# A change to a kernel

A Trainium2 kernel in raw Bass. Each change is traced through the code before it is run; then its result is given, and at the end why.

## The inputs

From the reference program:

~~~python
D_MODEL = 1024
BATCH = 1
SEQ = 256
DEPTH = 2
RET_HEADS = 8
RET_DK = 64
RET_DV = D_MODEL // RET_HEADS
RET_CHUNK = 128
RET_ROPE_BASE = 10000.0
ATT_HD = 64
ATT_HEADS = D_MODEL // ATT_HD
ATT_KV_HEADS = 4
WINDOW = 128
ATT_BLOCK = 128
ROPE_DIMS = ATT_HD // 4
ROPE_THETA = 500000.0
PEER_HEADS = 8
PEER_NKEYS = 128
PEER_EXPERTS = PEER_NKEYS * PEER_NKEYS
PEER_QDIM = 256
PEER_TOPK = 16
PEER_CHUNK = 128
EPS = 1e-6
NEG_INF = -1e30
kernel_name = "hybrid_retention_swa_peer_adaln"
_drawn_inputs = setup_inputs
def setup_inputs(seed: int = 0) -> dict:
    key = jax.random.key(seed)
    ks = jax.random.split(key, 18)
    D = D_MODEL
    in_w = 2 * RET_HEADS * RET_DK + 2 * RET_HEADS * RET_DV + ATT_HEADS * ATT_HD + 2 * ATT_KV_HEADS * ATT_HD + 2 * D
    nrm = jax.random.normal
    x = nrm(ks[0], (BATCH, SEQ, D), jnp.float32)
    c = nrm(ks[1], (BATCH, D), jnp.float32)
    positions = (jnp.arange(SEQ, dtype=jnp.int32)[None, :]
                 + jax.random.randint(ks[2], (BATCH, 1), 0, 1024, dtype=jnp.int32))
    ada_w = nrm(ks[3], (DEPTH, D, 6 * D), jnp.float32) * (0.2 * D ** -0.5)
    ada_b = nrm(ks[4], (DEPTH, 6 * D), jnp.float32) * 0.1
    norm1_g = 1.0 + 0.05 * nrm(ks[5], (DEPTH, D), jnp.float32)
    norm2_g = 1.0 + 0.05 * nrm(ks[6], (DEPTH, D), jnp.float32)
    w_in = nrm(ks[7], (DEPTH, D, in_w), jnp.float32) * D ** -0.5
    ret_gn_g = 1.0 + 0.05 * nrm(ks[8], (DEPTH, RET_HEADS * RET_DV), jnp.float32)
    sinks = 0.5 * nrm(ks[9], (DEPTH, ATT_HEADS), jnp.float32)
    w_out = nrm(ks[10], (DEPTH, D, D), jnp.float32) * D ** -0.5
    peer_wq = nrm(ks[11], (DEPTH, D, PEER_HEADS * PEER_QDIM), jnp.float32) * D ** -0.5
    peer_k1 = nrm(ks[12], (DEPTH, PEER_HEADS, PEER_NKEYS, PEER_QDIM // 2), jnp.float32) * (PEER_QDIM // 2) ** -0.5
    peer_k2 = nrm(ks[13], (DEPTH, PEER_HEADS, PEER_NKEYS, PEER_QDIM // 2), jnp.float32) * (PEER_QDIM // 2) ** -0.5
    peer_u = nrm(ks[14], (DEPTH, PEER_EXPERTS, D), jnp.float32) * D ** -0.5
    peer_v = nrm(ks[15], (DEPTH, PEER_EXPERTS, D), jnp.float32) * PEER_HEADS ** -0.5
    final_g = 1.0 + 0.05 * nrm(ks[16], (D,), jnp.float32)
    return {"x": x, "c": c, "positions": positions, "ada_w": ada_w, "ada_b": ada_b,
            "norm1_g": norm1_g, "norm2_g": norm2_g, "w_in": w_in, "ret_gn_g": ret_gn_g,
            "sinks": sinks, "w_out": w_out, "peer_wq": peer_wq, "peer_k1": peer_k1,
            "peer_k2": peer_k2, "peer_u": peer_u, "peer_v": peer_v, "final_g": final_g}
def setup_inputs(seed=0):
    import zlib
    import numpy as np
    out = dict(_drawn_inputs(seed))
    spreads = {}
    factors = {'norm1_g': 5.647, 'norm2_g': 5.557, 'ret_gn_g': 8.0, 'sinks': 32.762}
    for name, (base, spread) in spreads.items():
        noise = np.random.default_rng([zlib.crc32(name.encode()), seed]).standard_normal(out[name].shape)
        drawn = base * np.exp(spread * noise) if base else spread * noise
        out[name] = __import__('jax').numpy.asarray(drawn.astype(out[name].dtype))
    for name, factor in factors.items():
        out[name] = (out[name] * factor).astype(out[name].dtype)
    return out
~~~

## The kernel

This version passes the check below. Parts that the changes do not touch are left out, as marked.

~~~python
from contextlib import ExitStack
import concourse.bass as bass
import concourse.mybir as mybir
import numpy as np
F32 = mybir.dt.float32
F32R = mybir.dt.float32r
F16 = mybir.dt.float16
I32 = mybir.dt.int32
U32 = mybir.dt.uint32
ALU = mybir.AluOpType
ACT = mybir.ActivationFunctionType
AX_X = mybir.AxisListType.X
ds = bass.ds
P = 128
D = 1024
SEQ = 256
DEPTH = 2
EPS = 1e-6
KC = D // P
TB = SEQ // P
RH, RDK, RDV = 8, 64, 128
# ... lines 22 to 25 left out
PH, NKEYS, TOPK = 8, 128, 16
UNITS = TB * PH
# ... lines 28 to 30 left out
N_WIN = 52
N_ROT = 9
GA_RAW = 41
N_WOUT, N_WQ, N_U, N_V = KC, 2 * PH, NKEYS, NKEYS
# ... lines 35 to 37 left out
B_U = B_WQ + N_WQ
B_V = B_U + N_U
N_TOKEN = C_AQ - C_RV + C_GB - C_AV
E_WIN = N_WIN - N_TOKEN
E_WQ, E_U, E_ALL = E_WIN, E_WIN + N_WQ, E_WIN + N_WQ + N_U
N_BLOCKS = B_V + N_V
RING = 4
LONG = 16
N_MOD = 6 * KC
SH1, SC1, G1, SH2, SC2, G2 = range(0, N_MOD, KC)
MOD_FIRST = 2 * KC
MOD_GROUP = 4
MOD_V = G2
# ... lines 51 to 57 left out
N_GATE = SEQ // BATCH
POOL_TOK, ACT_TOK = 3, 4
GATE_SCALE = 1024.0
N_SPARSE = 32
SPARSE_LAYERS = (1,)
N_PICK = PH * TOPK
SP_GROUPS = P // N_SPARSE
SP_STEPS = N_PICK // SP_GROUPS
SP_SLOTS = 4
# ... lines 67 to 74 stand in the diff
W_PT0 = W_DS
W_HF = W_DS + RH * DW
W_SQ = W_HF + KC * SEQ
W_JUNK = W_SQ
W_ROT = W_SQ + 1024
W_DECAY = W_SQ + KC * SEQ
W_S0 = W_DECAY
W_PT1 = W_DECAY
W_TRIG = W_DECAY + RH * DW
# ... lines 84 to 86 left out
W_S1 = W_VTOK + TB * VW
# ... lines 88 to 99 left out
N_PROD = N_U - M_PROD
# ... lines 101 to 111 left out
    return PH * half + 2 * pair + one, 2 * pair + half
def sparse(l):
    return l in SPARSE_LAYERS
def dense_tokens(l):
    return SEQ - N_SPARSE if sparse(l) else SEQ
def n_gate(l):
    return dense_tokens(l) // BATCH
def gates_before(l):
    return sum(n_gate(a) for a in range(l))
# ... lines 121 to 129 stand in the diff
K_ALL = K_SEL + N_SPARSE
V_N1, V_N2, V_GN, V_FIN = 0, 16, 32, 48
V_ADAB = 56
V_SINK = V_ADAB + DEPTH * N_MOD
V_C = V_SINK + DEPTH * AH
V_ALL = V_C + KC
TWO_PI_1 = 6.28125
TWO_PI_2 = float(np.float32(2 * np.pi - 6.28125))
TWO_PI_3 = float(np.float32(2 * np.pi - 6.28125 - np.float64(np.float32(2 * np.pi - 6.28125))))
# ... lines 139 to 144 left out
class Steps:
    def __init__(self, eng, sem):
        self.eng, self.sem, self.n, self.shift = eng, sem, 0, 0
# ... lines 148 to 151 left out
    def wait(self, value=None):
        self.eng.wait_ge(self.sem, self.n + self.shift if value is None else value)
    def link(self, ins):
        self.done(ins)
        self.wait()
    def loop(self, count, per, body, first=0):
        start = self.n
        with self.eng.Fori(first, count) as i:
            self.shift = (i - first) * per if per else 0
            body(i)
            assert self.n - start == per, (self.n - start, per)
        self.n, self.shift = start + (count - first) * per, 0
def build(nc, x, c, positions, consts, decay, mask, vectors, ada, win, wout, wq, keys, u, v, u_rows, out):
    ctx = ExitStack()
    with ctx:
        def sb(name, shape, dt=F32):
            return ctx.enter_context(nc.sbuf_tensor(name, shape, dt))
        def sem(name):
            return ctx.enter_context(nc.semaphore(name))
        big = sb("big", [P, NKEYS * SEQ])
        xT = sb("xT", [P, KC, SEQ])
        h_both = sb("h_both", [P, 2, KC, SEQ], F32R)
        h_hi, h_lo = h_both[:, 0], h_both[:, 1]
# ... lines 175 to 182 stand in the diff
        mod_ring1 = hot2[:].rearrange("p s b n -> p s (b n)")
        con = sb("con", [P, K_ALL])
        vec = sb("vec", [P, V_ALL])
        mod = sb("mod", [P, DEPTH, N_MOD])
        alpha = sb("alpha", [P, KC])
        rt = sb("rt", [P, 3, SEQ])
        mod_sum = sb("mod_sum", [P, 2 * MOD_GROUP])
        small = sb("small", [P, 2, 4, AH])
        moment = sb("moment", [P, 4, TB * RH])
        acted = sb("acted", [P, 2, SEQ])
        iota16 = sb("iota16", [P, NKEYS], F16)
        row16 = sb("row16", [P, SEQ], F16)
        neg = sb("neg", [P, N_GATE, ACT_TOK])
        cond_t = sb("cond_t", [P, KC])
        spare = sb("spare", [P, 2 * N_PICK + 3 * SP_STEPS])
        ident_r = sb("ident_r", [P, P], F32R)
        ps = ctx.enter_context(nc.psum_tensor("ps", [P, 8, 512], F32))
# ... lines 200 to 202 left out
        sel = con[:, K_SEL:K_SEL + N_SPARSE]
        picked = spare[:, 0:2 * N_PICK].rearrange("p (a k) -> p a k", a=2)
        spread = spare[:, 2 * N_PICK:2 * N_PICK + 2 * SP_STEPS].rearrange("p (a k) -> p a k", a=2)
        dots = spare[:, 2 * N_PICK + 2 * SP_STEPS:]
        h_tok = cond
        def words(at, *shape):
            n = int(np.prod(shape))
            ap = big[:, at:at + n]
# ... lines 211 to 220 left out
        vtok = words(W_VTOK, TB, VW)
# ... lines 222 to 225 left out
        ro_tok = words(W_HF, TB * RH, RDV)
# ... lines 227 to 240 left out
        mixed = words(0, D)
# ... lines 242 to 250 left out
        hi_ready, lo_ready, block_done, out_taken = map(sem, ("hi_ready", "lo_ready", "block_done", "out_taken"))
        small_in, vec_in, x_in, c_in, pos_in = map(sem, ("small_in", "vec_in", "x_in", "c_in", "pos_in"))
        act_step, vec_step, unit_step = map(sem, ("act_step", "vec_step", "unit_step"))
        sig_c, cond_ready, angles, trig_made, trig_out, trig_in = map(sem, (
# ... lines 255 to 262 left out
        x_ready, sq_ready, ssq_ready, root_ready, scaled_x, hhi_ready, h_ready = map(sem, (
            "x_ready", "sq_ready", "ssq_ready", "root_ready", "scaled_x", "hhi_ready", "h_ready"))
        wide_copied = sem("wide_copied")
        swap_in = [sem(f"swap_in{s}") for s in range(2)]
        sin_done, rotated, v_copied = map(sem, ("sin_done", "rotated", "v_copied"))
        ret_scored, ret_decayed, ret_out, ret_copied = map(sem, ("ret_scored", "ret_decayed", "ret_out", "ret_copied"))
        gn_shift = sem("gn_shift")
        gn_mean, gn_sq, gn_std, gn_normed, gn_turned, gn_scaled, gates_in = map(sem, (
            "gn_mean", "gn_sq", "gn_std", "gn_normed", "gn_turned", "gn_scaled", "gates_in"))
        att_taken, mix_done = map(sem, ("att_taken", "mix_done"))
        att_scored, att_max, att_exp, att_prob, att_turned, att_copied, att_out = map(sem, (
            "att_scored", "att_max", "att_exp", "att_prob", "att_turned", "att_copied", "att_out"))
        att_masked = sem("att_masked")
        merged, mhi_ready, mlo_ready = map(sem, ("merged", "mhi_ready", "mlo_ready"))
        score_ready, score_copied = map(sem, ("score_ready", "score_copied"))
        shifted, exped, gates_ready, choice_turned, choices_ready = map(sem, (
            "shifted", "exped", "gates_ready", "choice_turned", "choices_ready"))
        hot1_ready, hot2_pool, hot2_act, hot2_dve, gate_mat, gate_used = map(sem, (
# ... lines 281 to 287 stand in the diff
        tok_spread = sem("tok_spread")
        row_in = [sem(f"row_in{a}") for a in range(SP_SLOTS)]
        result, stored = map(sem, ("result", "stored"))
# ... lines 291 to 296 stand in the diff
            def load(src, i, j, base, l):
                n = base + RING * i + j
                ge(sp, lo_ready, n - RING + 1)
                sp.dma_start(raw[:, j, :], src(l, RING * i + j)).then_inc(raw_in[j], 16)
            ada_all = ada.rearrange("l n p d -> (l n) p d")
            def mod_load(n, s, used):
                ge(sp, mod_used, used)
                sp.dma_start(mod_ring1[:, s, :], ada_all[n]).then_inc(mod_in1[s], 16)
            def swap(l, g):
                c, half = (2 * g, RDK // 2) if g < 4 else (C_AQ + 2 * (g - 4), AHD // 8)
                ge(sp, rotated, N_ROT * l + g - 1)
                sp.wait_ge(out_taken, l * EV + evicted(c + 1) + 1)
                for at in (0, half, RDK, RDK + half):
                    to = at + half if at % RDK == 0 else at - half
                    sp.dma_start(rot_tmp[to:to + half, g % 2], pj[at:at + half, c:c + 2, :]).then_inc(swap_in[g % 2], 16)
            def mods_first(g, which):
                for a in range(2):
                    n = (SH1, SC1)[which] + 2 * g + a
                    s = MOD_GROUP * g + 2 * which + a
                    by_pe = which and g >= PE_GROUP
# ... lines 317 to 322 left out
            sp.dma_start(xT[:], x).then_inc(x_in, 16)
            for which in range(2):
                mods_first(0, which)
            mods_first(2, 1)
            for which in range(2):
                mods_first(1, which)
# ... lines 329 to 338 left out
            srcs = [(N_WIN, lambda l, m: win[l, m]), (N_WOUT, lambda l, m: wout[l, m]),
                    (N_WQ, lambda l, m: wq[l, m]), (N_U, lambda l, m: u[l, m]), (N_V, lambda l, m: v[l, m])]
            for l in range(DEPTH):
                base = l * N_BLOCKS
                for q, (count, src) in enumerate(srcs):
                    first = 0
# ... lines 345 to 348 left out
                    if q == 0:
                        if l:
                            for j in range(RING):
                                load(src, 0, j, base, l)
                            sp.wait_ge(block_done, l * N_BLOCKS)
# ... lines 354 to 366 left out
                        first = N_WIN // RING
                    if q == 1:
# ... lines 369 to 371 left out
                        first = N_WOUT // RING
                    if q == 4 and l + 1 < DEPTH:
# ... lines 374 to 386 left out
                        first = n_both
                    if q == 3 and sparse(l):
# ... lines 389 to 392 left out
                        for g in range(SP_GROUPS - 1):
                            sp.dma_start(h_tok[N_SPARSE * g:N_SPARSE * (g + 1), :], h_tok[P - N_SPARSE:P, :]).then_inc(tok_spread, 16)
# ... lines 395 to 398 left out
                        for g in range(SP_GROUPS):
                            sp.dma_start(spread[N_SPARSE * g:N_SPARSE * (g + 1)],
                                         picked[P - N_SPARSE:P, :, SP_STEPS * g:SP_STEPS * (g + 1)]).then_inc(picks_spread, 16)
                        first = SPREAD_AT
# ... lines 403 to 406 left out
                    if q == 1:
                        sp.wait_ge(att_out, TB * (l + 1))
# ... lines 409 to 442 left out
        def _(act):
            st = Steps(act, act_step)
            def round_hi(n, j):
                act.wait_ge(raw_in[j], (n - j) * (16 // RING) + 16)
                ge(act, block_done, n - 1)
                nc.scalar.copy(w_hi[:, j % 2, :], raw[:, j, :]).then_inc(hi_ready, 1)
            def take(n, dst, func, j):
                act.wait_ge(block_done, n + 1)
                nc.scalar.activation(dst, bank(E[j % 2])[:, 0:SEQ], func).then_inc(out_taken, 1)
# ... lines 452 to 458 left out
            def squares(q):
                if q == 0:
                    root_table()
                for k in range(KC):
# ... lines 463 to 465 left out
                    else:
                        act.wait_ge(x_ready, KC * (q - 1) + k + 1)
                    nc.scalar.activation(sq[:, k, :], xT[:, k, :], ACT.Square).then_inc(sq_ready, 1)
# ... lines 469 to 485 left out
            for l in range(DEPTH):
                norm(2 * l, SH1, l * N_BLOCKS)
                def copy_v(f):
                    act.wait_ge(block_done, l * N_BLOCKS + C_RV + 4 * (f + 1))
                    for t in range(TB):
                        nc.scalar.copy(vtok[:, t, V_HALF * f:V_HALF * (f + 1)], bank((E, M)[f][t])).then_inc(v_copied, 1)
                def copy_av():
                    act.wait_ge(block_done, l * N_BLOCKS + C_GB)
                    nc.scalar.copy(vtok[:, :, D:VW], bank(M[1]).rearrange("p (t n) -> p t n", t=TB)).then_inc(v_copied, 1)
# ... lines 495 to 500 left out
                def square(g):
                    act.wait_ge(gn_mean, 4 * l + g + 1)
                    for i in range(4 * g, 4 * g + 4):
                        nc.scalar.activation(junk, ro_tok[:, i, :], ACT.Square, bias=moment[:, 1, i:i + 1],
                                             accum_out=moment[:, 2, i:i + 1]).then_inc(gn_sq, 1)
                        act.wait_ge(gn_sq, TB * RH * l + i + 1)
# ... lines 507 to 522 left out
                def exps(b, g):
                    w = P * (b + 1)
                    sm = small[:, b]
                    if g == 0:
                        act.wait_ge(att_max, TB * l + b + 1)
# ... lines 528 to 545 left out
                for m in range(N_WIN):
# ... lines 547 to 549 left out
                    if wide(l, m):
                        act.wait_ge(block_done, n + 1)
                        nc.scalar.copy(pj[:, m:m + 1, :], bank(E[m % 2])[:, SEQ:2 * SEQ]).then_inc(wide_copied, 1)
                    elif not (C_RV <= m < C_AQ or C_AV <= m < C_GB):
                        if wide(l, m - 1):
                            act.wait_ge(out_taken, l * EV + evicted(m))
# ... lines 556 to 587 left out
                    if m in (41, 42):
                        gb = pj[:, C_GB + 4 * (m - 41):C_GB + 4 * (m - 40), :]
                        act.wait_ge(out_taken, l * EV + evicted(GA_RAW))
# ... lines 591 to 596 left out
                act.wait_ge(block_done, l * N_BLOCKS + N_WIN)
# ... lines 598 to 606 left out
                def copy_scores(pair):
                    for g in (2 * pair, 2 * pair + 1):
                        act.wait_ge(score_ready, 8 * l + g + 1)
                        unit = PH * (g % 2) + 2 * pair
                        nc.scalar.copy(score[:, unit:unit + 2, :],
                                       bank(M[g % 2]).rearrange("p (a n) -> p a n", a=2)).then_inc(score_copied, 1)
# ... lines 613 to 622 left out
                def hot(b):
# ... lines 624 to 630 left out
                    st.wait()
# ... lines 632 to 640 left out
                nd = dense_tokens(l)
# ... lines 642 to 645 left out
                for m in range(N_U):
# ... lines 647 to 657 left out
                    act.wait_ge(block_done, n + 1)
# ... lines 659 to 664 left out
                    nc.scalar.activation(o, bank(E[m % 2])[:, 0:nd], ACT.Gelu).then_inc(out_taken, 1)
                    if m == 2:
                        copy_scores(3)
                    if sparse(l) and m in (TOK_AT + 2, TOK_AT + 3):
# ... lines 669 to 672 left out
                        nc.scalar.copy(h_tok[P - N_SPARSE:P, 512 * half:512 * (half + 1)], bank(M[half])[P - N_SPARSE:P]).then_inc(tok_copied, 1)
# ... lines 674 to 682 left out
                def outputs(i, end=False):
                    for j in range(RING):
                        m = RING * i + j
                        n = l * N_BLOCKS + B_V + m
                        if not (end and j >= 2):
                            act.wait_ge(block_done, n + 1)
                            round_p(m + 2, j % 2)
                        if not (end and (j == 3 or j == 2 and l == DEPTH - 1)):
                            round_hi(n + 2, (j + 2) % RING)
                act.wait_ge(producted, (l + 1) * N_PROD)
                if sparse(l):
                    st.loop(SP_ACT_AT // RING, 0, outputs)
                    act.wait_ge(row_used, SP_STEPS)
# ... lines 696 to 701 left out
                for g in range(0 if sparse(l) else 4):
                    if g < 3:
                        act.wait_ge(y_done, 3 * l + g + 1)
                    else:
                        act.wait_ge(block_done, (l + 1) * N_BLOCKS)
                    nc.scalar.activation(words(W_PJ, 4, 512)[:, g, :], bank(Y[2 * (g % 2) + g // 2]), ACT.Copy,
                                         scale=1.0 / GATE_SCALE).then_inc(y_copied, 1)
# ... lines 709 to 711 left out
        def _(dve):
            st = Steps(dve, vec_step)
            us = Steps(dve, unit_step)
            tt, ts, stt = nc.vector.tensor_tensor, nc.vector.tensor_scalar, nc.vector.scalar_tensor_tensor
            def low(n, j):
                dve.wait_ge(hi_ready, n + 1)
                tt(w_lo[:, j % 2, :], raw[:, j, :], w_hi[:, j % 2, :].bitcast(F32), ALU.subtract).then_inc(lo_ready, 1)
# ... lines 719 to 727 left out
            def angle(a, half):
# ... lines 729 to 740 left out
                else:
                    ts(sinw, ang, PI_SAFE, -PI_SAFE, ALU.min, ALU.max).then_inc(angles, 1)
# ... lines 743 to 746 left out
                    ts(cosw, ang, PI_SAFE, -PI_SAFE, ALU.min, ALU.max).then_inc(angles, 1)
# ... lines 748 to 765 left out
            def h_low(q, sh, k):
                dve.wait_ge(hhi_ready, KC * q + k + 1)
                stt(h_lo[:, k, :], hf[:, k, :], mod[:, q // 2, sh + k:sh + k + 1], h_hi[:, k, :].bitcast(F32),
                    ALU.add, ALU.subtract).then_inc(h_ready, 1)
            def first_mods(g):
                by_pe = g >= PE_GROUP
                mine = 2 if by_pe else MOD_GROUP
                at = MOD_GROUP * (g % 2)
                for j in range(mine):
                    dve.wait_ge(mod_in0[MOD_GROUP * g + j], 16)
                    row = mod_first[:, MOD_GROUP * g + j, :]
                    nc.vector.tensor_tensor_reduce(row, row, cond[:], 1.0, 0.0, ALU.mult, ALU.add,
                                                   mod_sum[:, at + j:at + j + 1]).then_inc(mod_used, MOD_GROUP // mine)
# ... lines 779 to 808 left out
            for l in range(DEPTH):
# ... lines 810 to 812 left out
                def rotate(g):
# ... lines 814 to 825 left out
                    st.wait()
                    tt(x2, x2, rot_tmp[:, g % 2], ALU.add).then_inc(rotated, 1)
# ... lines 828 to 851 left out
                def shift(b):
                    sm = small[:, b]
                    dve.wait_ge(att_masked, 8 * (TB * l + b + 1))
                    st.done(ts(sm[:, 1, :], sm[:, 0, :], -1.0, None, ALU.mult))
                    tt(sm[:, 3, :], sink, sm[:, 0, :], ALU.subtract).then_inc(att_max, 1)
                def probs(b, g):
# ... lines 858 to 860 left out
                    dve.wait_ge(att_exp, 4 * (TB * l + b) + g + 1)
# ... lines 862 to 866 left out
                def take_att(b):
                    dve.wait_ge(att_out, TB * l + b + 1)
# ... lines 869 to 873 left out
                def merge(g):
# ... lines 875 to 877 left out
                    dve.wait_ge(out_taken, l * EV + evicted(C_RG + 2 * g + 1) + 1)
# ... lines 879 to 883 left out
                    tt(h2, h2, r2, ALU.add).then_inc(merged, 1)
# ... lines 885 to 895 left out
                def add_wide(m):
                    at = [j for j in range(N_WIN) if wide(l, j)].index(m)
                    dve.wait_ge(wide_copied, at + 1)
                    tt(pj[:, m, :], pj[:, m, :], bank(E[m % 2])[:, 0:SEQ], ALU.add).then_inc(out_taken, 1)
# ... lines 900 to 945 left out
                for k in range(KC):
                    if k < KC - 2:
                        dve.wait_ge(mix_done, 3 * l + k // 2 + 1)
                    else:
                        dve.wait_ge(block_done, l * N_BLOCKS + B_WQ)
                    stt(xT[:, k, :], bank(4 + k // 2)[:, SEQ * (k % 2):SEQ * (k % 2 + 1)],
                        mod[:, l, G1 + k:G1 + k + 1], xT[:, k, :], ALU.mult, ALU.add).then_inc(x_ready, 1)
# ... lines 953 to 1011 left out
                nd = dense_tokens(l)
# ... lines 1013 to 1018 left out
                n0 = l * N_BLOCKS + B_U
# ... lines 1020 to 1033 left out
                def weigh(b, products):
                    if b == 0:
                        dve.wait_ge(ones_ready, (l + 1) * ((N_PROD + 3) // 4))
                        dve.wait_ge(out_taken, l * EV + E_U + M_PROD)
# ... lines 1038 to 1045 left out
                def product(m, weighed):
                    dve.wait_ge(out_taken, l * EV + E_U + m + 1)
                    if weighed:
                        dve.wait_ge(gate_used, gates_before(l) + weighed)
                    tt(acts[:, m, 0:nd], acts[:, m, 0:nd], acted[:, m % 2, 0:nd], ALU.mult).then_inc(producted, 1)
                def low_p(m, s):
                    dve.wait_ge(phi_ready, l * N_V + m + 1)
                    tt(p_lo[:, s, 0:nd], acts[:, ds(m, 1), 0:nd].rearrange("p a t -> p (a t)"),
                       p_hi[:, s, 0:nd].bitcast(F32), ALU.subtract).then_inc(plo_ready, 1)
                def stage_picks():
                    tail = slice(P - N_SPARSE, P)
                    a1, a2, g = (res[tail, a, PH:2 * PH, :].rearrange("p h k -> p (h k)") for a in range(3))
                    number, weight = picked[tail, 0, :], picked[tail, 1, :]
                    us.done(stt(number, a2, float(NKEYS), a1, ALU.mult, ALU.add))
                    us.link(ts(weight, g, GATE_SCALE, None, ALU.mult))
                    ts(number.bitcast(U32), number, float(l * NKEYS * NKEYS), None, ALU.add).then_inc(picks_ready, 1)
                def dot(j):
# ... lines 1063 to 1066 left out
                    nc.vector.tensor_tensor_reduce(row, row, h_tok[:], 1.0, 0.0, ALU.mult, ALU.add,
# ... lines 1068 to 1071 left out
                def mix(j):
                    n = SP_STEPS + j
                    dve.wait_ge(row_in[n % SP_SLOTS], 16 * (n // SP_SLOTS + 1))
                    row = rows_in[n % SP_SLOTS]
                    if j == 0:
                        dve.wait_ge(sp_weighed, 1)
                        ts(mixed, row, dots[:, j:j + 1], None, ALU.mult).then_inc(row_used, 1)
                    else:
                        dve.wait_ge(row_used, n)
                        stt(mixed, row, dots[:, j:j + 1], mixed, ALU.mult, ALU.add).then_inc(row_used, 1)
                weighed = products = 0
                for m in range(N_U):
                    low(n0 + m + 1, (n0 + m + 1) % RING)
# ... lines 1085 to 1089 left out
                    if m == N_U1 - 1:
                        us.wait()
                        us.link(tt(shift_w, gt, gt[:, :, 0:1].broadcast_to([P, UNITS, TOPK]), ALU.subtract))
                        nc.vector.tensor_copy(gt, shift_w).then_inc(shifted, 1)
                    if m == N_U1:
                        dve.wait_ge(exped, l + 1)
                        us.link(nc.vector.tensor_reduce(sums, gt, AX_X, ALU.add))
                        us.link(nc.vector.reciprocal(sums, sums))
                        tt(gt, gt, sums.unsqueeze(2).broadcast_to([P, UNITS, TOPK]), ALU.mult).then_inc(gates_ready, 1)
                        if sparse(l):
                            dve.wait_ge(gates_ready, l + 1)
                            stage_picks()
                    if m == TURN_AT + 1:
                        dve.wait_ge(choice_turned, l + 1)
                        turned_gate = bank(M[1])[:, 0:SEQ]
                        us.done(nc.vector.tensor_copy(row16[:], bank(M[0])[:, SEQ:2 * SEQ]))
                        nc.vector.tensor_copy(rt[:, 1, :], bank(M[0])[:, 0:SEQ]).then_inc(choices_ready, 1)
                        us.link(ts(gate16[:, 1, :], turned_gate, GATE_SCALE, None, ALU.mult))
                        us.link(stt(gate16[:, 0, :], turned_gate, GATE_SCALE, gate16[:, 1, :], ALU.mult, ALU.subtract))
                        ts(neg[:], rt[:, 2, :].rearrange("p (b t) -> p b t", t=BATCH)[:, :, POOL_TOK:POOL_TOK + ACT_TOK], -2.0, None,
# ... lines 1110 to 1112 left out
                        products += 1
                    for b in range(n_gate(l)):
                        if gate_after(l, b) == m - 1:
                            weigh(b, products)
                            weighed += 1
                        if gate_after(l, b) - 1 == m:
                            hot(b)
                assert weighed == n_gate(l)
                low_p(0, 0)
# ... lines 1122 to 1129 stand in the diff
                            low(n0 + RING * i + j + 1, (j + 1) % RING)
                        if ada_on and j % 2:
                            mod_block(j // 2, i * 16 + 16 * (MOD_WIN // 2 + 1))
                        if sparse(l):
                            for k in range(SP_STEPS):
                                if dot_at(k) == RING * i + j:
                                    dot(k)
                                if mix_at(k) == RING * i + j:
                                    mix(k)
                            if RING * i + j == SP_ACT_AT:
                                weigh_dots()
                    if ada_on:
                        mod_bias(2 * i + MOD_V, 2 * i + MOD_V + 2)
                first = 0
                if l + 1 < DEPTH:
                    first = (DEPTH * N_MOD - MOD_V) // 2
                    st.loop(first, 1, lambda i: outputs(i, True))
                if sparse(l):
                    for i in range(N_V // RING - 1):
                        outputs(i)
                else:
                    st.loop(N_V // RING - 1, 0, outputs, first=first)
                outputs(N_V // RING - 1, end=True)
                if l + 1 < DEPTH:
                    gains(l + 1, V_N1 + KC * (l + 1), SC1, 0, KC)
# ... lines 1155 to 1173 stand in the diff
        @block.tensor
        def _(pe):
            mm, turn = nc.tensor.matmul, nc.tensor.transpose
            def project(n, e, j, both=False, nd=SEQ):
                s = j % 2
                pe.wait_ge(hi_ready, n + 1)
                ge(pe, out_taken, e - 1)
                o = bank(E[s])[:, 0:nd]
                for k in range(KC):
                    w = w_hi[:, s, P * k:P * (k + 1)]
                    if both:
                        mm(bank(E[s]).rearrange("p (a t) -> p a t", a=2), w, h_both[:, :, k, :], start=(k == 0), stop=False,
                           skip_group_check=True)
                    else:
                        mm(o, w, h_hi[:, k, 0:nd], start=(k == 0), stop=False)
                        mm(o, w, h_lo[:, k, 0:nd], start=False, stop=False)
                pe.wait_ge(lo_ready, n + 1)
                for k in range(KC):
                    last = mm(o, w_lo[:, s, P * k:P * (k + 1)], h_hi[:, k, 0:nd], start=False, stop=(k == KC - 1),
                              skip_group_check=both)
                last.then_inc(block_done, 1)
            def first_scales(g):
# ... lines 1196 to 1198 left out
                for a in range(2):
                    for k in range(KC):
                        last = mm(bank(4 + g - PE_GROUP)[:, a:a + 1], mod_first[:, MOD_GROUP * g + 2 + a, P * k:P * (k + 1)],
                                  cond_t[:, k:k + 1], start=(k == 0), stop=(k == KC - 1))
                last.then_inc(scale_made, 1)
            def project_pair(q, n, e):
                o = [bank(E[s])[:, 0:SEQ] for s in range(2)]
                def with_hi(s, k):
                    mm(o[s], w_hi[:, s, P * k:P * (k + 1)], h_hi[:, k, :], start=(k == 0), stop=False)
                def with_lo(s, k):
                    return mm(o[s], w_hi[:, s, P * k:P * (k + 1)], h_lo[:, k, :], start=False, stop=(k == KC - 1))
                def low_with_hi(s, k):
                    mm(o[s], w_lo[:, s, P * k:P * (k + 1)], h_hi[:, k, :], start=False, stop=False)
                pe.wait_ge(hi_ready, n + 2)
                ge(pe, out_taken, e)
                pe.wait_ge(lo_ready, n + 1)
# ... lines 1215 to 1224 left out
                with_lo(0, KC - 1).then_inc(block_done, 1)
                pe.wait_ge(lo_ready, n + 2)
                for k in range(KC):
                    low_with_hi(1, k)
                with_lo(1, KC - 1).then_inc(block_done, 1)
            def stage(l, base, first, count):
                def body(i, first, blocks):
                    for j in range(blocks):
                        m = base + first + blocks * i + j
                        project(l * N_BLOCKS + m, l * EV + evicted(m), (first + j) % RING, nd=dense_tokens(l))
                ahead = count if count < 2 * LONG else count % LONG
                body(0, first, ahead)
                if count > ahead:
                    with pe.Fori(0, count // LONG) as i:
                        body(i, first + ahead, LONG)
            def square_sum(q, k):
                pe.wait_ge(sq_ready, KC * q + k + 1)
                last = mm(bank(E[1])[:, 0:SEQ], ones, sq[:, k, :], start=(k == 0), stop=(k == KC - 1))
# ... lines 1243 to 1249 left out
            for l in range(DEPTH):
                project_pair(2 * l, l * N_BLOCKS, l * EV)
                def project_v(m):
# ... lines 1253 to 1255 left out
                    def part(t, c, w, h):
                        return mm(o[t], h[:, 2 * q + c, P * t:P * (t + 1)], w[:, s, V_HALF * c:V_HALF * (c + 1)],
                                  start=(q == 0 and c == 0 and w is w_hi and h is h_hi),
                                  stop=(q == 3 and c == 1 and w is w_lo))
                    pe.wait_ge(hi_ready, n + 1)
                    for t in range(TB):
                        if f == 0 and q == 0:
                            pe.wait_ge(out_taken, l * EV + C_RV - 1 + t)
# ... lines 1264 to 1266 left out
                    pe.wait_ge(lo_ready, n + 1)
# ... lines 1268 to 1270 left out
                    last.then_inc(block_done, 1)
                def project_av(m):
                    n = l * N_BLOCKS + m
                    s, r = m % 2, m - C_AV
                    def part(t, c, w, h):
                        return mm(bank(M[1])[:, SEQ * t:SEQ * (t + 1)], h[:, 4 * r + c, P * t:P * (t + 1)],
                                  w[:, s, SEQ * c:SEQ * (c + 1)],
                                  start=(r == 0 and c == 0 and t == 0 and w is w_hi and h is h_hi),
                                  stop=(r == 1 and c == 3 and w is w_lo), skip_group_check=True)
                    pe.wait_ge(hi_ready, n + 1)
# ... lines 1281 to 1286 left out
                    pe.wait_ge(lo_ready, n + 1)
# ... lines 1288 to 1290 left out
                    last.then_inc(block_done, 1)
# ... lines 1292 to 1341 left out
                def turn_p(b, g):
                    hs = 4 // (b + 1)
                    pe.wait_ge(att_prob, 4 * (TB * l + b) + (g * hs + hs - 1) // 4 + 1)
# ... lines 1345 to 1352 left out
                def att_sum(b):
                    pe.wait_ge(att_copied, 12 * l + 4 * b + 4 * (b + 1))
                    if b:
                        pe.wait_ge(att_masked, 8 * TB * (l + 1))
# ... lines 1357 to 1390 left out
                for k in range(N_WOUT):
                    n = l * N_BLOCKS + B_WOUT + k
                    s = k % 2
                    begin, close = k == 0, k == N_WOUT - 1
                    pe.wait_ge(hi_ready, n + 1)
                    pe.wait_ge(mlo_ready, 4 * l + k // 2 + 1)
                    def part(m, which):
                        w = (w_hi, w_hi, w_lo)[which][:, s, P * m:P * (m + 1)]
                        hi, lo = (h_hi[:, k, :], h_lo[:, k, :]) if k >= 2 else (p_hi[:, k, :], p_lo[:, k, :])
                        return mm(bank(4 + m // 2)[:, SEQ * (m % 2):SEQ * (m % 2 + 1)], w, (hi, lo, hi)[which],
                                  start=begin and which == 0 and m % 2 == 0, stop=close and which == 2,
                                  skip_group_check=True)
                    if close:
                        pe.wait_ge(lo_ready, n + 1)
# ... lines 1405 to 1410 left out
                    else:
# ... lines 1412 to 1414 left out
                        pe.wait_ge(lo_ready, n + 1)
                        for m in range(KC):
                            last = part(m, 2)
                    last.then_inc(block_done, 1)
                pe.wait_ge(out_taken, l * EV + E_WIN)
                for k in range(KC):
                    square_sum(2 * l + 1, k)
                project_pair(2 * l + 1, l * N_BLOCKS + B_WQ, l * EV + E_WQ)
                def scores(pair):
                    if pair == 0:
                        pe.wait_ge(keys_in, 16 * (l + 1))
                    pe.wait_ge(out_taken, l * EV + E_WQ + 4 * pair + 4)
                    for g in (2 * pair, 2 * pair + 1):
                        if g >= 2:
                            pe.wait_ge(score_copied, 8 * l + g - 1)
                        for a in range(4):
                            h, side, t = 2 * pair + a // 2, a % 2, g % 2
                            last = mm(bank(M[g % 2])[:, P * a:P * (a + 1)], qt[:, 2 * h + side, P * t:P * (t + 1)],
                                      kt[:, 2 * h + side, :], start=True, stop=True)
                        last.then_inc(score_ready, 1)
                for m in range(2, N_WQ):
                    project(l * N_BLOCKS + B_WQ + m, l * EV + E_WQ + m, m % RING)
                    if m in (5, 9, 13):
                        scores((m - 5) // 4)
                for m in range(2):
                    project(l * N_BLOCKS + B_U + m, l * EV + E_U + m, m % RING, nd=dense_tokens(l))
                scores(3)
                def turn_tokens():
                    pe.wait_ge(score_copied, 8 * (l + 1))
                    pe.wait_ge(ident_ready, 1)
                    for k in range(KC):
                        for h in (h_hi, h_lo):
                            last = mm(bank(M[k // 4])[:, P * (k % 4):P * (k % 4 + 1)], h[:, k, SEQ - P:SEQ], ident_r[:],
                                      start=(h is h_hi and k % 4 == 0), stop=(h is h_lo and k % 4 == 3), skip_group_check=True)
                    last.then_inc(tok_turned, 1)
                if sparse(l):
# ... lines 1451 to 1455 left out
                def gate(b):
# ... lines 1457 to 1463 left out
                    for h in range(2):
                        for t in range(BATCH // 2):
                            o = bank(2 + 2 * (b % 2) + h)[:, P * t:P * (t + 1)]
                            k = BATCH // 2 * h + t
                            for c in (1, 0):
                                last = mm(o, hot2h[:, b % 2, k, c, :], hot1h[:, b % 2, k, :], start=(c == 1), stop=(c == 0))
                    last.then_inc(gate_mat, 1)
                for m in range(N_U1, N_U):
                    project(l * N_BLOCKS + B_U + m, l * EV + E_U + m, m % RING, nd=dense_tokens(l))
                    if m == TURN_AT:
                        pe.wait_ge(gates_ready, l + 1)
                        pe.wait_ge(score_copied, 8 * (l + 1))
                        if sparse(l):
                            pe.wait_ge(tok_copied, 2)
                        for a in range(3):
                            for t in range(TB):
                                o = bank(M[a // 2])[:, SEQ * (a % 2) + P * t:SEQ * (a % 2) + P * (t + 1)]
                                last = turn(o, res[:, a, PH * t:PH * (t + 1), :].rearrange("p a k -> p (a k)"), ident)
                        last.then_inc(choice_turned, 1)
                    for b in range(n_gate(l)):
                        if gate_after(l, b) == m:
                            if b == 0:
                                pe.wait_ge(choices_ready, 2 * (l + 1))
                            gate(b)
                nd = dense_tokens(l)
                def part(s, t, f, which, begin, close):
# ... lines 1490 to 1499 stand in the diff
                        n = l * N_BLOCKS + B_V + m
                        s = j % 2
                        pe.wait_ge(hi_ready, n + 1)
                        pe.wait_ge(phi_ready, l * N_V + m + 1)
                        for which in range(3):
                            if which == 1:
                                pe.wait_ge(plo_ready, l * N_V + m + 1)
# ... lines 1507 to 1537 stand in the diff
                pe.wait_ge(lo_ready, n + 1)
                q = 2 * l + 2
# ... lines 1540 to 1548 stand in the diff
                for f in range(2):
                    for t in range(TB):
                        for which in range(3):
                            last = part(1, t, f, which, False, which == 2)
                        if f and t:
                            last.then_inc(block_done, 1)
                        else:
                            last.then_inc(y_done, 1)
                for k in range(KC + 2):
                    if k < KC:
                        pe.wait_ge(y_copied, 4 * l + (4 if k >= KC // 2 else 2))
                        if k >= 2:
                            pe.wait_ge(x_ready, KC * (q - 1) + k - 1)
                        for t in range(TB):
                            src = words(W_PJ, 4, 512)[:, 2 * (k // 4) + t, P * (k % 4):P * (k % 4 + 1)]
                            last = turn(bank(M[k % 2])[:, P * t:P * (t + 1)], src, ident)
                        last.then_inc(y_turned, 1)
                    if k >= 2:
                        square_sum(q, k - 2)
def constants():
# ... lines 1569 to 1579 left out
    con[:, K_SEL:K_SEL + N_SPARSE] = np.tile(np.eye(N_SPARSE), (SP_GROUPS, 1))
# ... lines 1581 to 1588 left out
def kernel(x, c, positions, ada_w, ada_b, norm1_g, norm2_g, w_in, ret_gn_g, sinks, w_out,
# ... lines 1590 to 1596 left out
    def blocks(w):
# ... lines 1598 to 1603 left out
    at, start = {}, 0
    for name, w in widths.items():
        at[name] = np.arange(start, start + w)
        start += w
    heads = [h for a in (0, 8) for j in range(4) for h in (a + j, a + 4 + j)]
    at["aq"] = at["aq"].reshape(AH, AHD)[heads].reshape(-1)
    order = np.concatenate([at[n] for n in ("rq", "rk", "rv", "aq", "ak", "av", "gb", "ga", "rg")])
    win = blocks(arr["w_in"][:, :, order])
    rv, av = (arr["w_in"][:, :, at[n]] for n in ("rv", "av"))
# ... lines 1613 to 1647 left out
~~~

## The check

Each version is built for the chip and then run in the instruction-level simulator with its race detector on. The run must end, and the outputs must be finite and agree with the reference within bounds. A version can fail by a data race, a semaphore race, a deadlock, NaN or inf, wrong values, a read of memory that it has not written, or a refusal by the build. The simulator fills memory that was never written with NaN and refuses most reads of bytes that still belong to an earlier tile.

## Change 1, to the kernel above

~~~diff
--- before.py
+++ after.py
@@ -67,8 +67,9 @@
 SPREAD_AT = 19
 TOK_SPREAD_AT = 4
 TOK_AT = 7
-DOT_FIRST, MIX_FIRST, SP_SUM_AT = 2, 49, 96
-SP_ACT_AT = 48
+DOT_FIRST, MIX_FIRST, SP_SUM_AT = 2, 61, 120
+SP_ACT_AT = 60
+N_NARROW = 6
 W_PJ = 0
 W_DS = W_PJ + N_WIN * SEQ
 DW = SEQ + P
@@ -121,9 +122,9 @@
 def gate_after(l, b):
     return G_FIRST + b * 50 // n_gate(l)
 def dot_at(j):
-    return DOT_FIRST + 4 * j // 3
+    return DOT_FIRST + 57 * j // (SP_STEPS - 1)
 def mix_at(j):
-    return MIX_FIRST + 4 * j // 3
+    return MIX_FIRST + 57 * j // (SP_STEPS - 1)
 K_ID, K_ONE, K_IOTA = 0, 128, 256
 K_FR, K_FA, K_EPS = 384, 385, 386
 K_SEL = 388
@@ -175,8 +176,8 @@
         raw = sb("raw", [P, RING, D])
         w_hi = sb("w_hi", [P, 2, D], F32R)
         w_lo = sb("w_lo", [P, 2, D], F32R)
-        p_hi = sb("p_hi", [P, 2, SEQ], F32R)
-        p_lo = sb("p_lo", [P, 2, SEQ], F32R)
+        p_both = sb("p_both", [P, 2, 2, SEQ], F32R)
+        p_hi, p_lo = p_both[:, :, 0], p_both[:, :, 1]
         cond = sb("cond", [P, D])
         hot1 = sb("hot1", [P, 2, BATCH, NKEYS])
         hot2 = sb("hot2", [P, 2, BATCH, NKEYS])
@@ -281,7 +282,7 @@
             "hot1_ready", "hot2_pool", "hot2_act", "hot2_dve", "gate_mat", "gate_used"))
         ones_ready, score_used, producted = map(sem, ("ones_ready", "score_used", "producted"))
         phi_ready, plo_ready = map(sem, ("phi_ready", "plo_ready"))
-        y_done, y_copied, y_turned = map(sem, ("y_done", "y_copied", "y_turned"))
+        y_done, y_copied, y_turned, y_low = map(sem, ("y_done", "y_copied", "y_turned", "y_low"))
         ident_ready, picks_ready, picks_spread = map(sem, ("ident_ready", "picks_ready", "picks_spread"))
         tok_turned, tok_copied, row_used, sp_gelu, sp_weighed = map(sem, (
             "tok_turned", "tok_copied", "row_used", "sp_gelu", "sp_weighed"))
@@ -291,6 +292,7 @@
         EV = E_ALL
         bank = lambda b: ps[:, b, :]
         E, M, Y = (0, 1), (2, 3), (4, 5, 6, 7)
+        YC = (1, 0, 2, 3, 4, 5, 6, 7)
         block = ctx.enter_context(nc.Block())
         @block.sync
         def _(sp):
@@ -1122,8 +1124,18 @@
                 product(N_U - 1, weighed)
                 dve.wait_ge(producted, (l + 1) * N_PROD)
                 n0 = l * N_BLOCKS + B_V
+                def add_low(p):
+                    dve.wait_ge(block_done, n0 + N_V - N_NARROW + p)
+                    for k in (2 * p - 2, 2 * p - 1):
+                        stt(xT[:, k, :], bank(YC[k])[:, nd:nd + SEQ], mod[:, l, G2 + k:G2 + k + 1], xT[:, k, :],
+                            ALU.mult, ALU.add).then_inc(y_low, 1)
                 def outputs(i, ada_on=False, end=False):
                     for j in range(RING):
+                        p = RING * i + j - (N_V - N_NARROW) if sparse(l) else 0
+                        if sparse(l) and p == 0:
+                            st.link(ts(mod[:, l, G2:G2 + KC], mod[:, l, G2:G2 + KC], 1.0 / GATE_SCALE, None, ALU.mult))
+                        if 1 <= p <= KC // 2:
+                            add_low(p)
                         if not (end and j == RING - 1):
                             low_p(RING * i + j + 1, (j + 1) % 2)
                         if not (end and j == RING - 1 and l == DEPTH - 1):
@@ -1155,19 +1167,18 @@
                 else:
                     st.link(ts(alpha[:], vec[:, V_FIN:V_FIN + KC], RSTD_FACTOR, None, ALU.mult))
                 if sparse(l):
-                    st.link(ts(mod[:, l, G2:G2 + KC], mod[:, l, G2:G2 + KC], 1.0 / GATE_SCALE, None, ALU.mult))
+                    dve.wait_ge(y_low, KC)
                 for k in range(KC):
                     if not sparse(l):
                         dve.wait_ge(y_turned, KC * l + k + 1)
-                        y = bank(M[k % 2])[:, 0:SEQ]
+                        y, to = bank(M[k % 2])[:, 0:SEQ], xT[:, k, :]
                     else:
-                        if k < KC - 2:
-                            dve.wait_ge(y_done, 3 * l + k // 2 + 1)
+                        if k < KC - 1:
+                            dve.wait_ge(y_done, 3 * l + k + 1)
                         else:
                             dve.wait_ge(block_done, (l + 1) * N_BLOCKS)
-                        y = bank(Y[k // 2])[:, SEQ * (k % 2):SEQ * (k % 2 + 1)]
-                    stt(xT[:, k, :], y, mod[:, l, G2 + k:G2 + k + 1], xT[:, k, :],
-                        ALU.mult, ALU.add).then_inc(x_ready, 1)
+                        y, to = bank(YC[k])[:, 0:nd], xT[:, k, 0:nd]
+                    stt(to, y, mod[:, l, G2 + k:G2 + k + 1], to, ALU.mult, ALU.add).then_inc(x_ready, 1)
             rstd_chain(2 * DEPTH)
             for k in range(KC):
                 scale(k).then_inc(result, 1)
@@ -1490,10 +1501,43 @@
                     pp, vv = ((p_hi, w_hi), (p_lo, w_hi), (p_hi, w_lo))[which]
                     return mm(bank(Y[2 * t + f]), pp[:, s, P * t:P * (t + 1)], vv[:, s, 512 * f:512 * (f + 1)],
                               start=begin, stop=close, skip_group_check=True)
-                def part_y(s, c, which, begin):
+                def part_y(s, c, which):
                     pp, vv = ((p_hi, w_hi), (p_lo, w_hi), (p_hi, w_lo))[which]
-                    return mm(bank(Y[c // 2])[:, SEQ * (c % 2):SEQ * (c % 2) + nd], vv[:, s, P * c:P * (c + 1)], pp[:, s, 0:nd],
-                              start=begin and c % 2 == 0, stop=False, skip_group_check=True)
+                    return mm(bank(YC[c])[:, 0:nd], vv[:, s, P * c:P * (c + 1)], pp[:, s, 0:nd],
+                              start=False, stop=False, skip_group_check=True)
+                def both_y(s, c, begin):
+                    return mm(bank(YC[c])[:, 0:2 * nd].rearrange("p (a t) -> p a t", a=2), w_hi[:, s, P * c:P * (c + 1)],
+                              p_both[:, s, :, 0:nd], start=begin, stop=False, skip_group_check=True)
+                def outputs_y(i, blocks, first=False, last_ones=False):
+                    for j in range(blocks):
+                        m = RING * i + j
+                        n = l * N_BLOCKS + B_V + m
+                        s = j % 2
+                        begin = first and j == 0
+                        pe.wait_ge(hi_ready, n + 1)
+                        pe.wait_ge(plo_ready, l * N_V + m + 1)
+                        p = m - (N_V - N_NARROW) if last_ones else -1
+                        if p >= 0:
+                            held = (2 * p - 2, 2 * p - 1) if p else ()
+                            for which in range(3):
+                                if which == 2:
+                                    pe.wait_ge(lo_ready, n + 1)
+                                for c in range(KC):
+                                    if c not in held:
+                                        last = part_y(s, c, which)
+                            for c in held:
+                                pe.wait_ge(y_low, c + 1)
+                                for which in range(3):
+                                    last = part_y(s, c, which)
+                        else:
+                            for c in (2, 3, 4, 5, 6, 7, 0, 1):
+                                if begin and c == 0:
+                                    pe.wait_ge(out_taken, l * EV + E_U + N_U)
+                                both_y(s, c, begin)
+                            pe.wait_ge(lo_ready, n + 1)
+                            for c in range(KC):
+                                last = part_y(s, c, 2)
+                        last.then_inc(block_done, 1)
                 def outputs(i, blocks, first=False):
                     for j in range(blocks):
                         m = RING * i + j
@@ -1507,31 +1551,28 @@
                             if which == 2:
                                 pe.wait_ge(lo_ready, n + 1)
                             begin = first and j == 0 and which == 0
-                            if sparse(l):
-                                for c in range(KC):
-                                    last = part_y(s, c, which, begin)
-                            else:
-                                for t in range(TB):
-                                    for f in range(2):
-                                        last = part(s, t, f, which, begin, False)
+                            for t in range(TB):
+                                for f in range(2):
+                                    last = part(s, t, f, which, begin, False)
                         last.then_inc(block_done, 1)
                 def sum_mixed():
                     pe.wait_ge(row_used, 2 * SP_STEPS)
                     for c in range(KC):
-                        at = SEQ * (c % 2) + nd
-                        mm(bank(Y[c // 2])[:, at:at + N_SPARSE], mixed[:, P * c:P * (c + 1)], sel, start=False, stop=False,
+                        mm(bank(YC[c])[:, 2 * nd:2 * nd + N_SPARSE], mixed[:, P * c:P * (c + 1)], sel, start=False, stop=False,
                            skip_group_check=True)
-                outputs(0, RING, first=True)
                 if sparse(l):
+                    outputs_y(0, RING, first=True)
                     with pe.Fori(1, SP_SUM_AT // RING) as i:
-                        outputs(i, RING)
+                        outputs_y(i, RING)
                     sum_mixed()
-                    with pe.Fori(SP_SUM_AT // RING, N_V // RING - 1) as i:
-                        outputs(i, RING)
+                    for i in range(SP_SUM_AT // RING, N_V // RING - 1):
+                        outputs_y(i, RING, last_ones=True)
+                    outputs_y(N_V // RING - 1, RING - 1, last_ones=True)
                 else:
+                    outputs(0, RING, first=True)
                     with pe.Fori(1, N_V // RING - 1) as i:
                         outputs(i, RING)
-                outputs(N_V // RING - 1, RING - 1)
+                    outputs(N_V // RING - 1, RING - 1)
                 n = (l + 1) * N_BLOCKS - 1
                 pe.wait_ge(hi_ready, n + 1)
                 pe.wait_ge(plo_ready, (l + 1) * N_V)
@@ -1540,9 +1581,8 @@
                 if sparse(l):
                     for c in range(KC):
                         for which in range(3):
-                            last = part_y(1, c, which, False)
-                        if c % 2:
-                            last.then_inc(block_done if c == KC - 1 else y_done, 1)
+                            last = part_y(1, c, which)
+                        last.then_inc(block_done if c == KC - 1 else y_done, 1)
                     for k in range(KC):
                         square_sum(q, k)
                     continue
~~~

### Trace

1. Hunks in order.
 - Constants: `MIX_FIRST` 49→61, `SP_SUM_AT` 96→120, `SP_ACT_AT` 48→60, new `N_NARROW = 6`.
 - `dot_at`/`mix_at` get a slope of 57/31.
 - `p_both` [P,2,2,SEQ] replaces `p_hi` and `p_lo`, which become views of it.
 - Semaphore `y_low` is added, and the bank list `YC = (1,0,2,...,7)`.
 - DVE: `add_low`, an earlier scaling of `mod` G2, and a tail that reads `bank(YC[k])[:, 0:nd]`.
 - PE: `part_y` on `YC`, new `both_y` and `outputs_y`, `sum_mixed` at column 2*nd, `outputs` for dense layers only, and a `y_done` per chunk in the final block.

2. Numbers for the sparse layer, l = 1: nd = 256-32 = 224, 2*nd = 448, SP_GROUPS = 4, SP_STEPS = 32. `both_y` writes columns 0:448 from `p_both[:, s, :, 0:nd]`, a moving operand of 448 columns. `sum_mixed` writes 448:480. Everything stays below 512, inside one bank. Both sides of `both_y` are [P,2,224], so the shapes agree.

3. Does the algebra hold? Columns 0:224 collect p_hi·w_hi and p_hi·w_lo. Columns 224:448 collect p_lo·w_hi, and 448:480 hold the mixed rows of the last 32 tokens. `bank(YC[k])[:, nd:nd + SEQ]` is 224:480, exactly 256 wide: tokens 0..223 receive the low part and 224..255 the sparse result. The tail adds 0:224 to `xT[:, k, 0:nd]`. Each term lands once, scaled by the same `mod`.

4. PSUM bits. Each chunk has its own bank, and m = 0 passes `start=begin` for each. The Trainium skill's PSUM page says a first matmul clears the bits over the whole bank for its quadrants, so `sum_mixed` with `start=False` finds 448:480 clear and overwrites. Nothing restarts a bank afterwards; `part_y` is always `start=False`, which now suits every call because `both_y` comes first.

5. Taking over banks 0 and 1: may gelu still be reading them? At m = 0 the order is c = 2..7, 0, 1, and before c = 0 there is `pe.wait_ge(out_taken, l * EV + E_U + N_U)`. E_U+N_U = E_ALL = EV, so every U evacuation is in. Closed.

6. Taking over banks 2 and 3: gate matmuls used 2..5, and `weigh` consumes them on DVE. The first block waits for `plo_ready`, raised by `low_p(0, 0)`, which DVE issues after all weighs. Moreover `acts[0]` is not final until every gate has multiplied into it, and `low_p` waits for `phi_ready` of that rounded block. The exact wait in front of the first `round_p` is left out. Banks 4 and 5, holding the later odd gates (28 gates if BATCH is 8), already relied on that handover behind a weaker `phi_ready` wait. No printed line opens a race here.

7. The removed `phi_ready` wait in the loop: `low_p` has `dve.wait_ge(phi_ready, l * N_V + m + 1)` before raising `plo_ready`, so PE gets p_hi through DVE. Reuse of a p slot: ACT's `round_p(m + 2, ...)` follows block_done of m, and `low_p` follows that round. `both_y` reads both halves before block_done. Sound.

8. PE trips. `outputs_y(0)` covers m = 0..3; the Fori covers 4..119 with `last_ones` false, so p = -1 and no register comparison occurs. Then `sum_mixed`. Then i = 30 gives m = 120..123 with p = -2, -1, 0, 1; i = 31 with three blocks gives 124..126, p = 2, 3, 4. Block 127 is the final code. The last `both_y` is m = 121, so low columns are complete from there.

9. Does `add_low` collide with PE? At DVE step 123, p = 1, it waits for block_done n0+123, so block 122 is done, and reads YC[0], YC[1]. PE in block 123 has held (0,1): it writes the other six banks, then waits y_low ≥ 1 for c = 0 and ≥ 2 for c = 1. While DVE reads chunk 1, PE may write chunk 0, a different bank. p = 2, 3, 4 repeat with (2,3), (4,5), (6,7). Block 127 comes after y_low 8 on the same queue. No shared bank at any moment.

10. Deadlock around those waits? Block 122 needs `low_p(122)` and `low` of 122, both issued at DVE step 121, before the wait at step 123. Block 123 needs those of step 122, then y_low of step 123. Step 124 waits for block 123, whose inputs are all issued. Step 126 waits for block 125, fed by step 124; then it issues the low parts of 127. Step 127 has p = 5, no wait. ACT's rounds for m+2 hang only on earlier blocks. No cycle.

11. Schedule constants. dot_at(31) = 59, `weigh_dots` at 60, mix_at(0) = 61, mix_at(31) = 118. ACT runs 60/4 = 15 loops, then waits for row_used 32, met by step 59; DVE step 60 needs phi of 61, rounded at ACT m = 59. PE waits for row_used 64 after block 119; step 118 needs phi of 119, from block 117. All satisfiable. The slope is 57/31 > 1, so no step has two dots. The row loader is left out; printed counts per slot do not change.

12. `mixed` covers big words 0:1024, the acts of m = 0..3, first written at step 61 instead of 49: long consumed.

13. `mod` scaling at step 122: `st.link` waits for itself; the sparse DVE loop is Python-unrolled, so i is an integer and `st.n` is right. For dense layers p = 0, and `sparse(l) and p == 0` is false. The old scaling is removed, so it happens once.

14. Tail: `dve.wait_ge(y_low, KC)` orders the two in-place updates of xT. `y_done`: layer 0 gives 3, layer 1 gives 7; waits are 3+1..3+7, then block_done for k = 7. Matches.

15. `square_sum` writes bank 1 = YC[0]. It waits for sq_ready of k = 0, which follows x_ready of k = 0, whose stt read bank 1. The swapped order in `YC` makes this safe, and k = 1 reads bank 0.

16. Operands: the stt has one PSUM input, one SBUF input and a pointer scalar. `p_hi` as a strided view is used printed as `p_hi[:, k, :]` and `p_hi[:, s, 0:nd].bitcast(F32)`, both legal; some other uses are left out. SBUF size is the same.

17. No fault was found. The riskiest access is DVE reading low columns while PE still accumulates; `pe.wait_ge(y_low, c + 1)` with the block_done wait closes it. The reuse of bank 1 is closed by the x_ready chain. The forecast is a pass, with some doubt over unprinted uses of `p_hi` and the row loader.

Verdict before the run: it passes the check (chance of passing: 85 in 100).

### Result

The version passed the check. It also gave the right result on a Trainium2 chip.

## Why change 1 passed

A near version failed with a data race:

~~~text
PsumBankConflict: PSUM bank conflict (core 0): DVE READ(ps) and the earlier PE WRITE(ps) both use PSUM bank 1, partitions 0-31, and nothing orders them: the earlier instruction is PE instruction #14455 and engine DVE is only synchronized with PE instructions through #14428.
Prior Instruction I-20588 :  PE Matmult out=[dt.float32@ps_set+512:[[4096, 128], [1, 224]]] in=[dt.float32r@p_both_set+512:[[1024, 128], [1, 224]], dt.float32r@w_lo_set+1024:[[2048, 128], [1, 128]]] start_tensor_calc=False stop_tensor_calc=False tile_size=(128, 128) tile_position=(0, 0)  update:S[y_done]++1
[cut]
~~~

From that version to this one (the hunks that bear on the fault; 3 others are left out):

~~~diff
--- before.py
+++ after.py
@@ -70,5 +70,5 @@
 DOT_FIRST, MIX_FIRST, SP_SUM_AT = 2, 61, 120
 SP_ACT_AT = 60
-N_NARROW = 2
+N_NARROW = 6
 W_PJ = 0
 W_DS = W_PJ + N_WIN * SEQ
@@ -1504,5 +1509,5 @@
                     return mm(bank(YC[c])[:, 0:2 * nd].rearrange("p (a t) -> p a t", a=2), w_hi[:, s, P * c:P * (c + 1)],
                               p_both[:, s, :, 0:nd], start=begin, stop=False, skip_group_check=True)
-                def outputs_y(i, blocks, first=False, narrow=None):
+                def outputs_y(i, blocks, first=False, last_ones=False):
                     for j in range(blocks):
                         m = RING * i + j
@@ -1512,8 +1517,17 @@
                         pe.wait_ge(hi_ready, n + 1)
                         pe.wait_ge(plo_ready, l * N_V + m + 1)
-                        if j == narrow:
-                            for which in range(2):
+                        p = m - (N_V - N_NARROW) if last_ones else -1
+                        if p >= 0:
+                            held = (2 * p - 2, 2 * p - 1) if p else ()
+                            for which in range(3):
+                                if which == 2:
+                                    pe.wait_ge(lo_ready, n + 1)
                                 for c in range(KC):
-                                    part_y(s, c, which)
+                                    if c not in held:
+                                        last = part_y(s, c, which)
+                            for c in held:
+                                pe.wait_ge(y_low, c + 1)
+                                for which in range(3):
+                                    last = part_y(s, c, which)
                         else:
                             for c in (2, 3, 4, 5, 6, 7, 0, 1):
@@ -1521,7 +1535,7 @@
                                     pe.wait_ge(out_taken, l * EV + E_U + N_U)
                                 both_y(s, c, begin)
-                        pe.wait_ge(lo_ready, n + 1)
-                        for c in range(KC):
-                            last = part_y(s, c, 2)
+                            pe.wait_ge(lo_ready, n + 1)
+                            for c in range(KC):
+                                last = part_y(s, c, 2)
                         last.then_inc(block_done, 1)
                 def outputs(i, blocks, first=False):
~~~

The easiest place to break is `add_low`. DVE reads columns `nd:nd + SEQ` of a bank while PE is still accumulating columns `0:nd`, and disjoint columns do not help. The message and the Trainium skill's PSUM page agree that two engines on one bank and quadrant must be ordered.

The passing code orders them per pair of banks. `add_low(1)` waits for `block_done` n0+123, so blocks 0 to 122 are finished. In block 123, PE leaves chunks 0 and 1 (banks 1 and 0) until `pe.wait_ge(y_low, c + 1)`. Blocks 124, 125 and 126 do the same for the next three pairs, so block 127 follows `y_low` 8.

The near version's DVE lines are not printed. The message has DVE synchronized with PE only through #14428, and the near version's printed `outputs_y` lines hold no `y_low` wait on PE. The message names a PE write to bank 1 carrying `y_done`, which is chunk 0's last matmul in the final block. The 27 instructions after #14428, through #14455, fit the 24 matmuls of a narrow block 126 plus three. That suggests a DVE wait for blocks through 125 only, which also fits `N_NARROW = 2`. The DVE read is not named; it is likely the `stt` with k = 0.

The trace in hindsight. The forecast was right. Step 9 decided it: it found the held pairs, the `y_low` waits and the absence of a shared bank. The result supports that handover and step 10's claim of no cycle.

Step 3 is false in part: "Columns 224:448 collect p_lo·w_hi" holds for blocks 0 to 121 only. In blocks 122 to 127, `part_y` with `which == 1` adds that product to columns 0:224. The total is unchanged, because both ranges are added to `xT` with the same factor.

Steps 6, 11, 12 and 16 rested partly on left-out lines: the first `round_p` and its wait, `BATCH`, the row loader, the layout of `acts`, and other uses of `p_hi`. The pass shows no failure there in this run.

To carry over. When a change makes one engine read part of a PSUM bank before accumulation there ends, check that every later matmul into that bank waits for the read, even where the columns are disjoint.
